# A change to a kernel

A Trainium2 kernel in raw Bass. Each change is traced through the code before it is run; then its result is given, and at the end why.

## The inputs

From the reference program:

~~~python
D_MODEL = 1024
BATCH = 1
SEQ = 1024
DEPTH = 1
DEC_BATCH = 8
DEC_SEQ = 16
PAST_LEN = 512
CHUNK = 64
RMS_EPS = 1e-6
L2_EPS = 1e-6
A_HEADS = 8
A_HEAD_DIM = 64
A_WIDTH = A_HEADS * A_HEAD_DIM
A_PREV_CHUNKS = 8
A_REACH = A_PREV_CHUNKS * CHUNK
A_BAND = A_REACH + CHUNK
MAX_REL = 128
B_HEADS = 4
B_DK = 128
B_DV = 128
B_KW = B_HEADS * B_DK
B_VW = B_HEADS * B_DV
B_CONV_CH = 2 * B_KW + B_VW
CONV_WIDTH = 4
D_FF = 4 * D_MODEL
IN_SPLIT_SIZES = (A_WIDTH, A_WIDTH, A_WIDTH, B_CONV_CH, B_VW, B_HEADS, B_HEADS, D_MODEL, D_MODEL)
IN_COLS = sum(IN_SPLIT_SIZES)
kernel_name = "hybrid_chunkband_attn_gated_deltanet_step"
_drawn_inputs = setup_inputs
def setup_inputs(seed: int = 0) -> dict:
    key = jax.random.key(seed)
    ks = jax.random.split(key, 24)
    f32 = jnp.float32
    cache_len = min(A_REACH, PAST_LEN)
    def nrm(k, shape, scale):
        return jax.random.normal(k, shape, f32) * scale
    def gain(k, shape):
        return 1.0 + 0.02 * jax.random.normal(k, shape, f32)
    return {
        'x_prompt': nrm(ks[0], (BATCH, SEQ, D_MODEL), 1.0),
        'x_sample': nrm(ks[1], (DEC_BATCH, DEC_SEQ, D_MODEL), 1.0),
        'cache_attn_k': nrm(ks[2], (DEPTH, DEC_BATCH, cache_len, A_HEADS, A_HEAD_DIM), 1.0),
        'cache_attn_v': nrm(ks[3], (DEPTH, DEC_BATCH, cache_len, A_HEADS, A_HEAD_DIM), 1.0),
        'state_conv': nrm(ks[4], (DEPTH, DEC_BATCH, CONV_WIDTH - 1, B_CONV_CH), 1.0),
        'state_delta': nrm(ks[5], (DEPTH, DEC_BATCH, B_HEADS, B_DK, B_DV), B_DK ** -0.5),
        'norm_mix_pre': gain(ks[6], (DEPTH, D_MODEL)),
        'w_in': nrm(ks[7], (DEPTH, D_MODEL, IN_COLS), D_MODEL ** -0.5),
        'rel_bias': nrm(ks[8], (DEPTH, A_HEADS, 2 * MAX_REL + 1), 0.2),
        'conv_w': nrm(ks[9], (DEPTH, CONV_WIDTH, B_CONV_CH), CONV_WIDTH ** -0.5),
        'a_log': jnp.log(jax.random.uniform(ks[10], (DEPTH, B_HEADS), f32, 1.0, 16.0)),
        'dt_bias': nrm(ks[11], (DEPTH, B_HEADS), 0.1),
        'delta_norm_w': gain(ks[12], (DEPTH, B_DV)),
        'w_proj_a': nrm(ks[13], (DEPTH, A_WIDTH, D_MODEL), A_WIDTH ** -0.5),
        'w_proj_b': nrm(ks[14], (DEPTH, B_VW, D_MODEL), B_VW ** -0.5),
        'w_out': nrm(ks[15], (DEPTH, D_MODEL, D_MODEL), D_MODEL ** -0.5),
        'norm_mix_post': gain(ks[16], (DEPTH, D_MODEL)),
        'norm_mlp_pre': gain(ks[17], (DEPTH, D_MODEL)),
        'w_up': nrm(ks[18], (DEPTH, D_MODEL, D_FF), D_MODEL ** -0.5),
        'w_down': nrm(ks[19], (DEPTH, D_FF, D_MODEL), D_FF ** -0.5),
        'norm_mlp_post': gain(ks[20], (DEPTH, D_MODEL)),
    }
def setup_inputs(seed=0):
    import zlib
    import numpy as np
    out = dict(_drawn_inputs(seed))
    spreads = {}
    factors = {'dt_bias': 3.915,
     'delta_norm_w': 37.28,
     'norm_mix_post': 10.265,
     'norm_mlp_pre': 37.399,
     'norm_mlp_post': 64.425,
     'rel_bias': 6.114,
     'cache_attn_k': 3.377}
    for name, (base, spread) in spreads.items():
        noise = np.random.default_rng([zlib.crc32(name.encode()), seed]).standard_normal(out[name].shape)
        drawn = base * np.exp(spread * noise) if base else spread * noise
        out[name] = __import__('jax').numpy.asarray(drawn.astype(out[name].dtype))
    for name, factor in factors.items():
        out[name] = (out[name] * factor).astype(out[name].dtype)
    return out
~~~

## The kernel

This version passes the check below. Parts that the changes do not touch are left out, as marked.

~~~python
import math
from contextlib import ExitStack
import concourse.bass as bass
from concourse import mybir
ALU = mybir.AluOpType
ACT = mybir.ActivationFunctionType
AX = mybir.AxisListType
F32 = mybir.dt.float32
F32R = mybir.dt.float32r
P = 128
D = 1024
DC = D // P
TP = 1024
NB, TS = 8, 16
T = TP + NB * TS
NT = T // P
NPT = TP // P
TG, NTG = 384, T // 384
AH, AD = 8, 64
AW = AH * AD
REACH = 512
NR = 128
HB, DK = 4, 128
CW = 4
CONV = 3 * HB * DK
CC = CONV // P
FF = 4 * D
EPS = 1e-6
NEG = -1.0e30
COL_Z = 3 * AW + CONV
COL_AB = COL_Z + HB * DK
COL_GATE = COL_AB + 2 * HB
# ... lines 33 to 38 stand in the diff
    shape = list(a.shape)
    shape[at] = n
# ... lines 41 to 43 left out
def sems(env, tag, *names):
    made = [env.nc.alloc_semaphore(name=f"{tag}_{n}") for n in names]
    env.sems += made
    return made
def clear_sems(env):
    env.nc.clear_and_free_semaphores(env.sems)
    env.nc.all_engine_barrier()
    env.sems = []
def weight_pipe(env, tag, memory):
    w = Env()
    w.raw, w.hi, w.lo = memory
    w.landed = sems(env, tag, *[f"w_landed{i}" for i in range(WRING)])
    w.hi_made, w.lo_made, w.prod = sems(env, tag, "w_hi_made", "w_lo_made", "prod")
    return w
def slab_memory(env, tag, c):
    return [[c.enter_context(env.nc.sbuf_tensor(f"{tag}_{kind}{i}", [P, DC, P], dt)) for i in range(WRING)]
            for kind, dt in (("w_raw", F32), ("w_hi", F32R), ("w_lo", F32R))]
def load_slab(sp, w, i, s, src):
    sp.wait_ge(w.lo_made, 2 * i + s + 1)
    sp.dma_start(w.raw[s][:, :, :], src).then_inc(w.landed[s], 16)
def split_hi(act, w, i, s, last=None):
    act.wait_ge(w.landed[s], 16 * i + 16)
    act.wait_ge(*(last or (w.prod, NTG * (2 * i + s + 1))))
    act.activation(w.hi[s][:, :, :], w.raw[s][:, :, :], ACT.Copy).then_inc(w.hi_made, 1)
def split_lo(pool, w, i, s):
# ... lines 69 to 80 stand in the diff
    return pool.affine_select(out=out, in_=out, compare_op=op, fill=fill, base=base,
                              pattern=pattern, channel_multiplier=cm)
def stage_norm_in(env):
    nc, I = env.nc, env.inp
    squared, rooted, inv, diag_made, turned, gained, hi_made, lo_even, lo_odd, const, st_turned, st_copied, vec, gain_in = sems(
        env, "n", "squared", "rooted", "inv", "diag_made", "turned", "gained", "hi_made", "lo_even", "lo_odd",
        "const", "st_turned", "st_copied", "vec", "gain_in")
    xl = sems(env, "n", *[f"x_landed{t}" for t in range(NT)])
    wab_clear, = sems(env, "n", "wab_clear")
    RING, HRING = 4, 6
    with ExitStack() as c:
# ... lines 92 to 98 left out
        st = c.enter_context(nc.sbuf_tensor("n_state", [NB * (CW - 1), CONV], F32))
        own = [c.enter_context(nc.psum_tensor(f"n_ps{i}", [P, 512], F32)) for i in range(2)]
        banks = [own[0], own[1], env.ps[NTG - 1], env.ps[2 * NTG - 1]]
        ps = [bank[:, :].rearrange("p (k t) -> p k t", t=P) for bank in banks]
# ... lines 103 to 108 left out
        w = env.w_in_pipe
        w_in = I["w_in"].rearrange("l (c p) n -> p (l c) n", p=P)
# ... lines 111 to 117 stand in the diff
        def gain(dve, g):
            dve.wait_ge(turned, g + 1)
# ... lines 120 to 198 left out
        def _(pool):
# ... lines 200 to 215 left out
            pool.sem_inc(w.lo_made, WRING)
# ... lines 217 to 219 left out
                    split_lo(pool, w, 0, SLAB_AT.index(t + 1))
        @block.tensor
# ... lines 222 to 236 stand in the diff
                pe.wait_ge(diag_made, t + 1)
                for g in (2 * t, 2 * t + 1):
# ... lines 239 to 258 left out
def stage_in_proj(env):
    nc, I = env.nc, env.inp
    with ExitStack() as c:
        w = env.w_in_pipe
        free, out_s0, out_s1, ab_made, conv_in, conv_y, conv_c, silued, tail, halo = sems(
            env, "i", "free", "sent0", "sent1", "ab_made", "conv_in", "conv_y", "conv_c", "silued", "tail", "halo")
        ab_rows, ab_read, gated, gact = sems(env, "i", "ab_rows", "ab_rows_read", "gates_dve", "gates_act")
        sent = (out_s0, out_s1)
        env.proj_sent = [(sem, 16 * (sum(NSLAB) // 2) + 16) for sem in sent]
        prod = w.prod
        wab, ab_land = env.wab, env.ab_land
        at = env.arena
# ... lines 271 to 275 left out
        st = [staged(f"i_out{i}", [P, T]) for i in range(2)]
# ... lines 277 to 279 left out
        ps = env.ps
# ... lines 281 to 287 left out
        block = c.enter_context(nc.Block())
        NA, NZ = 3 * AW // P, COL_Z // P
# ... lines 290 to 296 stand in the diff
                for s in range(2):
                    load_slab(sp, w, i, s, w_in[:, :, bass.ds((2 * i + s) * P, P)])
            for s in range(2):
                sp.wait_ge(sent[s], 16 * (NA // 2) + 16)
            for dst, row, sem in ((env.v, 2 * AW, env.v_in), (env.q, 0, env.qk_in), (env.k, AW, env.qk_in)):
# ... lines 302 to 312 left out
        def store(act, i, s):
            act.dma_start(env.proj[bass.ds((2 * i + s) * P, P), :], st[s][:, :]).then_inc(sent[s], 16)
        @block.scalar
        def _(act):
            for s in range(2):
                split_hi(act, w, 1, s)
                act.wait_ge(free, 3 * s + 3 + CREDIT)
                act.dma_start(env.proj[s * P:(s + 1) * P, :], st[s][:, :]).then_inc(sent[s], 16)
# ... lines 321 to 324 left out
            act.activation(sp_e[:, :, :], sp_e[:, :, :], ACT.Exp, scale=-1.0).then_inc(gact, 1)
            act.wait_ge(gact, 3)
# ... lines 327 to 332 stand in the diff
                        split_hi(act, w, i + 1, s)
                        evacuated(i, s)
                        store(act, i, s)
            plain(1, NA // 2)
            with act.Fori(NA // 2, NZ // 2) as i:
                for s in range(2):
# ... lines 339 to 341 left out
                    act.wait_ge(sent[s], 16 * i + 16)
# ... lines 343 to 345 left out
            with act.Fori(NZ // 2, NZ // 2 + 2) as i:
                for s in range(2):
                    split_hi(act, w, i + 1, s)
                    evacuated(i, s)
                    act.wait_ge(sent[s], 16 * i + 16)
# ... lines 351 to 360 stand in the diff
        def _(dve):
            dve.sem_inc(free, CREDIT)
            for s in range(2):
                dve.sem_inc(sent[s], 16)
# ... lines 365 to 369 left out
            for s in range(2):
                for g in range(NTG):
                    dve.wait_ge(prod, 3 * s + g + 1 + CREDIT)
# ... lines 373 to 377 left out
            for x in range(2):
                part = slice(64 * x, 64 * x + 64)
# ... lines 380 to 390 left out
            step(dve.scalar_tensor_tensor(out=sp_e[:, :, :], in0=sp_m[:, :, :], scalar=2.0, in1=at_[:, :, :],
                                          op0=ALU.mult, op1=ALU.subtract))
            dve.wait_ge(gact, 4)
# ... lines 394 to 409 stand in the diff
                    n = 2 * i + s - NA
                    cc = n
# ... lines 412 to 415 left out
                    for g in range(NTG):
                        m = 3 * (2 * i + s) + g
                        dve.wait_ge(prod, m + 1 + CREDIT)
# ... lines 419 to 453 left out
            with dve.Fori(NZ // 2, NZ // 2 + 2) as i:
                for s in range(2):
                    dve.wait_ge(silued, 2 * i + s - NA + 1)
# ... lines 457 to 463 stand in the diff
            for g in range(NTG):
# ... lines 465 to 473 stand in the diff
                first = TP + 64 * n if n < 2 else 64 * (n - 2)
                for x in range(2):
# ... lines 476 to 490 stand in the diff
    KEYS = 5 * P
    STEP = AH + 1
    NU = NPT * STEP
# ... lines 494 to 502 stand in the diff
        env, "a", "ext_made", "pre_made", "pre_read_act", "pre_read_dve", "bias_made", "saved")
    s_made, s_read, s_part, p_made, p_scaled = sems(
        env, "a", "s_made", "s_read", "s_part", "p_made", "p_scaled")
    tr_made, tr_read, av_made, av_read, r_made, qd_made, tk_made, tk_read = sems(
        env, "a", "tr_made", "tr_read", "av_made", "av_read", "r_made", "qd_made", "tk_made", "tk_read")
    with ExitStack() as c:
        def sb(name, shape):
            return c.enter_context(nc.sbuf_tensor("a_" + name, shape, F32))
        q, k, v = env.q, env.k, env.v
        vt = sb("v_tok", [P, NT, AW])
        k_out = nc.alloc_sbuf_tensor_at("a_k_out", [P, NT - NPT // 2, AW], F32, offset=env.ob_at)
        tail_out = nc.alloc_sbuf_tensor_at("a_tail_out", [ROWS, CONV], F32,
                                           offset=env.ob_at + 4 * (NT - NPT // 2) * AW)
        bias = sb("bias", [P, AH, KEYS])
        FAR = KEYS - 2 * P
        bias_s = sb("bias_s", [P, REACH + TS])
        bias_own = sb("bias_own", [P, 2 * P - TS])
        rb = sb("rb", [AH, 2 * NR + 1])
        spare = env.ob_at + 4 * (NT - NPT // 2) * AW + 4 * CONV
# ... lines 522 to 531 stand in the diff
            f"a_s{i}", [P, KEYS], F32, offset=late + 4 * KEYS * (i - 3)) for i in range(SR)]
        assert late + 8 * KEYS + 8 * P <= env.c_at + 16 * T
        nmax, rsum, rinv = sb("nmax", [P, SR]), sb("rsum", [P, SR]), sb("rinv", [P, SR])
        part = sb("part", [P, 1])
# ... lines 536 to 551 stand in the diff
            return b * STEP + AH
        def keys_of(u):
# ... lines 554 to 559 stand in the diff
            return keys_of(u)[2] if prompt(u) else 5
        def tiles(u):
            return sum(1 + (blocks(n) > 4) for n in range(u))
        def group(u):
            return 5 * (u // STEP) + u % STEP // 2
# ... lines 565 to 572 left out
        STEPS = NU + 8
        side = {j: n for n, j in enumerate(j for st in range(STEPS) for j in side_jobs(st))}
        @block.sync
        def _(sp):
            sp.dma_start(rb[:, :], I["rel_bias"].rearrange("l h r -> (l h) r")).then_inc(rb_in, 16)
            sp.wait_ge(ext_made, 2)
            sp.dma_start(scratch, ext[:, :]).then_inc(ext_out, 16)
# ... lines 580 to 599 stand in the diff
            for name, src in (("k", k_out[:, 0:half, :]), ("v", vt[:, half:NPT, :])):
                sp.dma_start(O_[f"prompt_{name}"].rearrange("l a (t p) h d -> p (l a t) (h d)", p=P),
                             src).then_inc(saved, 16)
            for name, src in (("k", k_out[:, half, :]), ("v", vt[:, NPT, :])):
                sp.dma_start(O_[f"sample_{name}"].rearrange("l b t h d -> (l b t) (h d)"),
                             src).then_inc(saved, 16)
            sp.dma_start(O_["prompt_conv"].rearrange("l a w c -> (l a w) c"),
# ... lines 607 to 619 stand in the diff
            done = 0
            def step(ins):
# ... lines 622 to 653 left out
            for x in range(2):
                part = slice(64 * x, 64 * x + 64)
# ... lines 656 to 664 left out
            step(pool.tensor_copy(bias[:, :, 0:FAR], bc(bias[:, :, FAR], 2, FAR)))
            pool.memset(bias[64:P, :, 0:64], NEG).then_inc(far_made, 1)
# ... lines 667 to 672 stand in the diff
            bank = banks[n % 4]
            if kind == "v":
# ... lines 675 to 683 left out
        def _(act):
            for n in range(0, NPRE, 2):
                pre_read(act, n, lambda d, x: act.activation(d, x, ACT.Copy), pre_a)
            def turned(u):
                act.wait_ge(tr_made, tiles(u) + 1)
                if u == AH + 2:
                    act.wait_ge(saved, 16 * 6)
                if u >= 4:
                    act.wait_ge(av_made, group(u - 4) + 1)
                n = min(blocks(u), 4) * P
                act.activation(turned_p(u)[:, 0:n], TR[:, 0:n], ACT.Copy).then_inc(tr_read, 1)
# ... lines 695 to 700 stand in the diff
                if kind == "X":
                    stood = TK[:, 0:P].rearrange("p (j w q) -> p j w q", w=2, q=TS)
                    act.activation(env.oa[0:64, :, TP + TS * x:TP + TS * (x + 1)], stood[0:64, :, 0, :], ACT.Copy)
                    act.activation(env.oa[64:P, :, TP + TS * x:TP + TS * (x + 1)], stood[64:P, :, 1, :], ACT.Copy
# ... lines 705 to 713 stand in the diff
                if st < NU:
                    n = keys_of(st)[2] * P if prompt(st) else KEYS
                    act.wait_ge(s_read, st + 1)
                    if st >= SR:
                        act.wait_ge(r_made, st - SR + 1)
                    x = s[st % SR][:, 0:n]
                    act.activation(x, x, ACT.Exp, scale=-1.0, bias=nmax[:, st % SR:st % SR + 1],
# ... lines 721 to 726 stand in the diff
            dve.tensor_scalar(ext[:, 0:2 * P], rb[:, 1:2 * NR + 1], 1.0 / SC, None, ALU.mult).then_inc(ext_made, 1)
            dve.tensor_scalar(ext[:, 2 * P:3 * P], rb[:, 2 * NR:2 * NR + 1].to_broadcast([AH, P]), 1.0 / SC, None, ALU.mult
                              ).then_inc(ext_made, 1)
            for i in range(2):
                dve.memset(qd[i][:, :, :], 0.0).then_inc(qd_made, 1)
            dve.memset(bias_own[:, :], NEG).then_inc(bias_made, 1)
# ... lines 733 to 736 left out
            dve.memset(bias[0:64, :, KEYS - 64:], NEG).then_inc(bias_made, 1)
            dve.wait_ge(bias_made, 2)
# ... lines 739 to 745 stand in the diff
                    dve.wait_ge(p_made, u - SR + 1)
                least = nmax[:, r:r + 1]
                if prompt(u):
                    b, h, n, _ = keys_of(u)
# ... lines 750 to 769 stand in the diff
                dve.wait_ge(p_made, u + 1)
# ... lines 771 to 776 left out
            def out(u):
                dve.wait_ge(av_made, group(u) + 1)
                if prompt(u):
# ... lines 780 to 783 left out
                    dve.tensor_copy(env.oa[:, h // 2, b * P:(b + 1) * P], O[:, 0:P]).then_inc(av_read, 1)
                else:
# ... lines 786 to 791 stand in the diff
                    if prompt(st):
                        soft(st + 1)
                if st + 1 < NU and not prompt(st + 1):
# ... lines 795 to 797 left out
                    if b >= 2:
                        dve.wait_ge(s_made, stream(b - 2) + 1)
# ... lines 800 to 805 left out
                if 0 <= u < NU and (u % STEP % 2 or not prompt(u)):
                    out(u)
# ... lines 808 to 813 stand in the diff
                if n >= 4:
# ... lines 815 to 834 left out
            def scores_pair(u):
# ... lines 836 to 859 stand in the diff
                if u:
# ... lines 861 to 869 left out
            def side_turn(j):
                kind, x = j
                if side[j]:
                    pe.wait_ge(tk_read, side[j])
                if kind == "X":
                    pe.wait_ge(av_read, group(stream(x)) + 1)
# ... lines 876 to 884 stand in the diff
                pe.wait_ge(tr_read, tiles(u + 2))
                if u:
                    pe.wait_ge(av_read, group(u))
                b, h, n, k0 = keys_of(u)
# ... lines 889 to 893 left out
                last.then_inc(av_made, 1)
            def values_stream(u):
# ... lines 896 to 917 stand in the diff
                        values_stream(u)
                    elif u % STEP % 2:
# ... lines 920 to 922 left out
def stage_delta(env):
    nc, I, O_ = env.nc, env.inp, env.out
# ... lines 925 to 936 left out
    STEPS = ["pair", "turn", "x0", "x0t"] + [f"{j}{x}" for j in range(1, len(LEVELS)) for x in "ab"] + ["solve"]
# ... lines 938 to 940 left out
        at = 0 if len(ns) == 4 or g + 1 == NG else 2
# ... lines 942 to 977 left out
        last = GROUPS[-1]
# ... lines 979 to 983 left out
        kind, n, s = item
# ... lines 985 to 998 left out
        for kind in ("grp", "prep", "scan", "heads", "fin"):
# ... lines 1000 to 1004 left out
        for kind in ("grp", "prep", "scan", "heads", "fin"):
# ... lines 1006 to 1018 left out
    z_in, sq_made, gates, gsum, gexp, cleared, dstep, osq, own, sent, mem4_made = sems(
        env, "d", "z_landed", "sq_made", "gates", "gate_sums", "gate_exps", "cleared", "dstep", "o_squared",
        "state_sent", "states_sent", "member4")
    st_l, = sems(env, "d", "states_landed")
    ahead0, ahead1, ahead_hi = sems(env, "d", "slab0_landed", "slab1_landed", "slab0_hi")
    with ExitStack() as c:
        def sb(name, shape):
            return c.enter_context(nc.sbuf_tensor("d_" + name, shape, F32))
# ... lines 1027 to 1037 left out
        KQ = [sb(f"kq{i}", [P, 2, 2, L]) for i in range(4)]
# ... lines 1039 to 1047 left out
        S, Sd = sb("state", [P, 2, 2, P]), sb("state_decayed", [P, 2, 2, P])
# ... lines 1049 to 1623 left out
def stage_tail(env):
    nc, I, O_ = env.nc, env.inp, env.out
# ... lines 1626 to 1647 left out
    hi_made, lo_made = sems(env, "t", "slab_hi", "slab_lo")
# ... lines 1649 to 1661 left out
    sq3, root3, inv3, y3_made, out_pool, out_dve, sent, base3, gained3 = sems(
        env, "t", "acc_squared", "root3", "inv3", "y3_made", "out_pool", "out_dve", "sent", "last_mean", "last_gained")
    with ExitStack() as c:
        where = env.tail_at
        def at(name, shape, dt=F32, offset=None):
# ... lines 1667 to 1671 left out
        both = env.both
# ... lines 1673 to 1729 left out
        def group(g):
            return slice(g * TG, (g + 1) * TG)
# ... lines 1732 to 1755 left out
            def gates(i):
                m, g = MSTEP[i]
                if i >= G4:
                    sp.wait_ge(ml_made, i - G4 + 1)
                row = (NSLAB[0] + m) * P
                for k in range(2):
                    sp.dma_start(gate[i % G4][:, k, :], env.proj[row + k * D:row + k * D + P, group(g)]
                                 ).then_inc(g_in[i % G4], 16)
# ... lines 1764 to 2125 left out
        def _(pe):
# ... lines 2127 to 2199 left out
            def row_pair(i, d, first, last):
# ... lines 2201 to 2203 left out
                for a in range(2):
                    h, lo = (flat(x) for x in made_in(("d", i, a)))
# ... lines 2206 to 2249 left out
def build(nc, inp, out):
    with ExitStack() as ctx:
        env = Env()
        env.nc, env.inp, env.out, env.sems = nc, inp, out, []
        def sb(name, shape, dt=F32, c=ctx):
            return c.enter_context(nc.sbuf_tensor(name, shape, dt))
        env.ident = sb("ident", [P, P])
        env.eps = sb("eps", [P, 1])
        env.gains = sb("gains", [P, 1, DC])
        env.proj = nc.dram_tensor("proj", [sum(NSLAB) * P, T], F32).ap()
        env.resid = nc.dram_tensor("resid", [NT, P, D], F32).ap()
        env.arena = (nc.sbuf_base + 31) // 32 * 32
        env.both = sb("oa_ob", [P, DC, T])
        env.oa, env.ob = env.both[:, 0:4, :], env.both[:, 4:8, :]
        env.ob_at = env.arena + DC * T // 2 * 4
        env.tail_at = env.arena + DC * T * 4
        top = nc.sbuf_usable_end // 32 * 32 - 4 * SLAB
        env.raw = [nc.alloc_sbuf_tensor_at(f"t_raw{i}", [P, DC, P], F32, offset=top + i * SLAB) for i in range(2)]
        env.hi0, env.lo0 = (nc.alloc_sbuf_tensor_at(f"t_{kind}0", [P, DC, P], F32R, offset=top + (2 + i) * SLAB)
                            for i, kind in enumerate(("hi", "lo")))
        env.top = top
        with ExitStack() as mix:
# ... lines 2272 to 2286 left out
            env.c0 = nc.alloc_sbuf_tensor_at("d_c0", [P, CC, 256], F32, offset=env.c_at)
            env.conv_tail = sb("conv_tail", [P, CC, (NB + 1) * (CW - 1)], c=mix)
# ... lines 2289 to 2296 stand in the diff
                    env.credit = 2 * NTG
                    env.ps = [xc.enter_context(nc.psum_tensor(f"i_ps{i}", [P, 512], F32)) for i in range(2 * NTG)]
                    stage_norm_in(env)
                    env.q, env.k, env.v = (
                        qkv.enter_context(nc.sbuf_tensor(n, [P, 4, T], F32, side="right")) for n in ("q", "k", "v"))
# ... lines 2302 to 2314 left out
def kernel(**inputs):
# ... lines 2316 to 2321 left out
    for name in _INS:
        a = _np.ascontiguousarray(inputs[name])
        arrays[f"in_{name}"] = a
        inp[name] = nc.dram_tensor(f"in_{name}", a.shape, _mybir.dt.from_np(a.dtype), kind="ExternalInput").ap()
# ... lines 2326 to 2330 left out
~~~

## The check

Each version is built for the chip and then run in the instruction-level simulator with its race detector on. The run must end, and the outputs must be finite and agree with the reference within bounds. A version can fail by a data race, a semaphore race, a deadlock, NaN or inf, wrong values, a read of memory that it has not written, or a refusal by the build. The simulator fills memory that was never written with NaN and refuses most reads of bytes that still belong to an earlier tile.

## Change 1, to the kernel above

~~~diff
--- before.py
+++ after.py
@@ -33,6 +33,7 @@
 NSLAB = (COL_AB // P, 2 * D // P)
 LEVELS = (1, 2, 4, 8, 16, 32)
 WRING = 2
+KEPT = T - TG
 SLAB = 4 * DC * P
 def bc(ap, at, n):
     a = ap.unsqueeze(at)
@@ -69,12 +70,12 @@
     pool.wait_ge(w.hi_made, 2 * i + s + 1)
     pool.tensor_tensor(w.lo[s][:, :, :], w.raw[s][:, :, :], w.hi[s][:, :, :].bitcast(F32),
                        ALU.subtract).then_inc(w.lo_made, 1)
-def slab_products(pe, w, s, x_hi, x_lo, out, chunks, tokens):
+def slab_products(pe, w, s, x_hi, x_lo, out, chunks):
     n = 3 * len(chunks)
     k = 0
     for c in chunks:
         for a, b in ((w.lo, x_hi), (w.hi, x_lo), (w.hi, x_hi)):
-            last = pe.matmul(out, a[s][:, c, :], b[:, c, tokens], start=k == 0, stop=k == n - 1)
+            last = pe.matmul(out, a[s][:, c, :], b[:, c, :], start=k == 0, stop=k == n - 1)
             k += 1
     return last
 def select(pool, out, pattern, base, cm, fill=0.0, op=ALU.is_ge):
@@ -111,7 +112,8 @@
         AHEAD = 2
         SLAB_AT = (4, 5)
         def out_of(x_part, g):
-            return x_part[:, 4 * (g % 2):4 * (g % 2) + 4, (g // 2) * P:(g // 2 + 1) * P]
+            t = g // 2
+            return x_part[t // 3][:, 4 * (g % 2):4 * (g % 2) + 4, t % 3 * P:(t % 3 + 1) * P]
         def split(act, g):
             act.wait_ge(gained, g + 1)
             act.activation(out_of(env.x_hi, g), h[:, g % HRING, :, :], ACT.Copy).then_inc(hi_made, 1)
@@ -222,15 +224,14 @@
         def _(pe):
             pe.sem_inc(w.prod, env.credit)
             def products(sl, g, part):
-                tokens = slice(g * TG, (g + 1) * TG)
                 if part == 0:
                     pe.wait_ge(w.lo_made, sl + 1 + WRING)
                     pe.wait_ge(lo_even, NTG * (g + 1))
                     pe.wait_ge(lo_odd, NTG * (g + 1))
                 for cc in range(part * DC // 2, (part + 1) * DC // 2):
-                    for a, b in ((w.lo, env.x_hi), (w.hi, env.x_lo), (w.hi, env.x_hi)):
-                        last = pe.matmul(env.ps[NTG * sl + g][:, 0:TG], a[sl][:, cc, :], b[:, cc, tokens],
-                                         start=cc == 0 and a is w.lo, stop=cc == DC - 1 and a is w.hi and b is env.x_hi)
+                    for a, b in ((w.lo, env.x_hi[g]), (w.hi, env.x_lo[g]), (w.hi, env.x_hi[g])):
+                        last = pe.matmul(env.ps[NTG * sl + g][:, 0:TG], a[sl][:, cc, :], b[:, cc, :],
+                                         start=cc == 0 and a is w.lo, stop=cc == DC - 1 and a is w.hi and b is env.x_hi[g])
                 if part == 1:
                     last.then_inc(w.prod, 1)
             for t in range(NT):
@@ -290,7 +291,10 @@
         NS = sum(NSLAB)
         w_in = I["w_in"].rearrange("l (c p) n -> p (l c) n", p=P)
         HALF = NS // 2
+        GATES_AT = NSLAB[0] // 2
         CREDIT = env.credit
+        def counts(g, groups):
+            return NTG - g if g == groups - 1 else 1
         @block.sync
         def _(sp):
             with sp.Fori(1, NSLAB[0] // 2) as i:
@@ -327,6 +331,8 @@
             act.activation(sp_e[:, :, :], sp_e[:, :, :], ACT.Ln, bias=1.0).then_inc(gact, 1)
             def evacuated(i, s):
                 act.wait_ge(free, 3 * (2 * i + s) + 3 + CREDIT)
+            def store_gates(i, s):
+                act.dma_start(env.proj[bass.ds((2 * i + s) * P, P), 0:KEPT], st[s][:, 0:KEPT]).then_inc(sent[s], 16)
             def plain(a, b):
                 with act.Fori(a, b) as i:
                     for s in range(2):
@@ -351,10 +357,14 @@
                     act.activation(st[s][:, :], y[s][:, :], ACT.Silu).then_inc(silued, 1)
                     act.wait_ge(silued, 2 * i + s - NA + 3)
                     store(act, i, s)
-            plain(NZ // 2 + 2, HALF - 1)
+            with act.Fori(GATES_AT, HALF - 1) as i:
+                for s in range(2):
+                    split_hi(act, w, i + 1, s)
+                    evacuated(i, s)
+                    store_gates(i, s)
             for s in range(2):
                 evacuated(HALF - 1, s)
-                store(act, HALF - 1, s)
+                store_gates(HALF - 1, s)
             act.wait_ge(env.v_in, 16)
             act.wait_ge(env.qk_in, 32)
         @block.vector
@@ -394,16 +404,16 @@
             step(dve.tensor_tensor(sp_m[:, :, :], sp_m[:, :, :], sp_e[:, :, :], ALU.add))
             step(dve.tensor_scalar(sp_m[:, :, :], sp_m[:, :, :], -1.0, None, ALU.mult))
             step(dve.tensor_tensor(env.g[:, :, :], sp_m[:, :, :], bc(env.alog[:, :], 1, 2 * NT), ALU.mult))
-            def plain(a, b):
+            def plain(a, b, groups):
                 with dve.Fori(a, b) as i:
                     for s in range(2):
                         dve.wait_ge(sent[s], 16 * i + 16)
-                        for g in range(NTG):
+                        for g in range(groups):
                             m = 3 * (2 * i + s) + g
                             dve.wait_ge(prod, m + 1 + CREDIT)
                             dve.tensor_copy(st[s][:, g * TG:(g + 1) * TG],
-                                            ps[3 * s + g][:, 0:TG]).then_inc(free, 1)
-            plain(1, NA // 2)
+                                            ps[3 * s + g][:, 0:TG]).then_inc(free, counts(g, groups))
+            plain(1, NA // 2, NTG)
             dve.wait_ge(halo, 2)
             with dve.Fori(NA // 2, NZ // 2) as i:
                 for s in range(2):
@@ -457,7 +467,7 @@
                     for g in range(NTG):
                         dve.wait_ge(prod, 3 * (2 * i + s) + g + 1 + CREDIT)
                         dve.tensor_copy(y[s][:, g * TG:(g + 1) * TG], ps[3 * s + g][:, 0:TG]).then_inc(free, 1)
-            plain(NZ // 2 + 2, HALF)
+            plain(GATES_AT, HALF, NTG - 1)
         @block.tensor
         def _(pe):
             pe.wait_ge(ab_land, 16)
@@ -465,9 +475,9 @@
                 if g == 2:
                     pe.wait_ge(ab_read, 2)
                 for k in range(2 * DC):
-                    part = (env.x_lo, env.x_hi)[k // DC]
+                    part = (env.x_lo, env.x_hi)[k // DC][g]
                     last = pe.matmul(rows[g][32 * (k % 4):32 * (k % 4) + 32, 0:TG], wab[:, k % DC, :],
-                                     part[:, k % DC, g * TG:(g + 1) * TG].bitcast(F32), start=k < 4, stop=k >= 2 * DC - 4)
+                                     part[:, k % DC, :].bitcast(F32), start=k < 4, stop=k >= 2 * DC - 4)
                 last.then_inc(ab_rows, 1)
             pe.wait_ge(ab_read, NTG + 1)
             for n in range(2 * NT):
@@ -476,15 +486,17 @@
                     last = pe.matmul(pab[64 * x:64 * x + 64, n, :], ab_row[:, first:first + 64],
                                      strips[:, :], start=True, stop=True)
             last.then_inc(ab_made, 1)
-            with pe.Fori(1, HALF) as i:
-                for s in range(2):
-                    pe.wait_ge(w.lo_made, 2 * i + s + 1 + WRING)
-                    for g in range(NTG):
-                        m = 3 * (2 * i + s) + g
-                        pe.wait_ge(free, m + 1)
-                        last = slab_products(pe, w, s, env.x_hi, env.x_lo, ps[3 * s + g][:, 0:TG],
-                                             range(DC), slice(g * TG, (g + 1) * TG))
-                        last.then_inc(prod, 1)
+            def slabs(a, b, groups):
+                with pe.Fori(a, b) as i:
+                    for s in range(2):
+                        pe.wait_ge(w.lo_made, 2 * i + s + 1 + WRING)
+                        for g in range(groups):
+                            m = 3 * (2 * i + s) + g
+                            pe.wait_ge(free, m + 1)
+                            last = slab_products(pe, w, s, env.x_hi[g], env.x_lo[g], ps[3 * s + g][:, 0:TG], range(DC))
+                            last.then_inc(prod, counts(g, groups))
+            slabs(1, GATES_AT, NTG)
+            slabs(GATES_AT, HALF, NTG - 1)
 def stage_attention(env):
     nc, I, O_ = env.nc, env.inp, env.out
     SC = AD ** -0.5
@@ -494,9 +506,10 @@
     SR = 5
     HIST = CW - 1
     ROWS = (NB + 1) * HIST
-    k_l0, v_l0, k_l1, v_l1 = sems(env, "a", "k_cache_landed0", "v_cache_landed0", "k_cache_landed1",
-                                  "v_cache_landed1")
-    k_landed, v_landed = (k_l0, k_l1), (v_l0, v_l1)
+    k_landed, v_landed = sems(env, "a", "k_cache_landed", "v_cache_landed")
+    w_landed, w_hi_made, w_lo_made, g_prod, g_free, g_sent0, g_sent1 = sems(
+        env, "a", "gate_w_landed", "gate_w_hi", "gate_w_lo", "gate_products", "gate_read", "gates_sent0", "gates_sent1")
+    g_sent = (g_sent0, g_sent1)
     rb_in, ext_out, hank_in, sb_in, picked = sems(env, "a", "rb_in", "ext_out", "hank_in", "sb_in", "picked")
     far_made, = sems(env, "a", "far_made")
     ext_made, pre_made, pre_a, pre_d, bias_made, saved = sems(
@@ -522,10 +535,9 @@
         ext = nc.alloc_sbuf_tensor_at("a_ext", [AH, 3 * P], F32, offset=spare)
         so = nc.alloc_sbuf_tensor_at("a_stream_out", [P, P], F32, offset=spare + 12 * P)
         assert spare + 16 * P <= env.tail_at
-        kc = [sb(f"k_cache{i}", [P, 4, AW]) for i in range(2)]
-        vc = [sb(f"v_cache{i}", [P, 4, AW]) for i in range(2)]
-        kt = [sb(f"k_cache_t{i}", [P, 4, REACH]) for i in range(2)]
-        hank = kt[0][:, :, :].rearrange("p a b -> p (a b)").rearrange("p (h m) -> p h m", m=2 * P)
+        kc, vc = sb("k_cache", [P, 4, AW]), sb("v_cache", [P, 4, AW])
+        kt = sb("k_cache_t", [P, 4, REACH])
+        hank = kt[:, :, :].rearrange("p a b -> p (a b)").rearrange("p (h m) -> p h m", m=2 * P)
         qd = [sb(f"q_diag{i}", [P, 4, 2 * TS]) for i in range(2)]
         late = env.c_at + 4 * CC * 256
         s = [sb(f"s{i}", [P, KEYS]) if i < 3 else nc.alloc_sbuf_tensor_at(
@@ -536,16 +548,27 @@
         pt = [sb(f"p_t{i}", [P, KEYS]) if i < 2 else nc.alloc_sbuf_tensor_at(
             f"a_p_t{i}", [P, KEYS], F32, offset=env.ob_at + 4 * KEYS * (i - 2)) for i in range(4)]
         first_pt = [nc.alloc_sbuf_tensor_at(f"a_first_p_t{i}", [P, P], F32, offset=late + 8 * KEYS + 4 * P * i) for i in range(2)]
-        S = [c.enter_context(nc.psum_tensor(f"a_S{i}", [P, 1024], F32)) for i in range(2)]
+        SB = c.enter_context(nc.psum_tensor("a_S", [P, 1536], F32))
         TR = c.enter_context(nc.psum_tensor("a_TR", [P, 1024], F32))
-        TK, O = (c.enter_context(nc.psum_tensor(f"a_{name}", [P, 512], F32)) for name in ("TK", "O"))
+        TK, O, GP = (c.enter_context(nc.psum_tensor(f"a_{name}", [P, 512], F32)) for name in ("TK", "O", "GP"))
+        NGATE, GSTEPS, GSTART = NSLAB[1], 4, 4
+        w_raw = nc.alloc_sbuf_tensor_at("a_gate_w", [P, DC, P], F32, offset=env.c_at)
+        w_at = (env.c_at + SLAB, env.ob_at + 8 * KEYS)
+        w_hi, w_lo = ([nc.alloc_sbuf_tensor_at(f"a_gate_w_{kind}{i}", [P, DC, P], F32R, offset=w_at[i] + k * SLAB)
+                       for i in range(2)] for k, kind in enumerate(("hi", "lo")))
+        g_out = [nc.alloc_sbuf_tensor_at(f"a_gate_out{i}", [P, TG], F32,
+                                         offset=env.ob_at + 8 * KEYS + 2 * SLAB + 4 * TG * i) for i in range(2)]
+        assert 8 * KEYS + 2 * SLAB + 8 * TG <= 4 * (NT - NPT // 2) * AW + 4 * CONV and 3 * SLAB <= 4 * CC * 256
+        def gate_part(st):
+            n = st - GSTART
+            return divmod(n, GSTEPS) if 0 <= n < NGATE * GSTEPS else (None, None)
         scratch = nc.dram_tensor("bias_ext", [AH, 3 * P], F32).ap()
         overlap = bass.AP(scratch.tensor, 0, [[1, P], [3 * P, AH], [1, 2 * P]])
         block = c.enter_context(nc.Block())
         PRE = ([("v", t) for t in range(NT)] + [("k", t) for t in range(NPT // 2, NT)]
                + [("tail", t) for t in range(CC // 4)] + [("bias", t) for t in range(AH // 2)])
         NPRE = len(PRE)
-        banks = [S[0][:, 0:512], S[0][:, 512:1024], S[1][:, 0:512], S[1][:, 512:1024]]
+        banks = [SB[:, 0:512], SB[:, 512:1024], SB[:, 1024:1536], GP[:, :]]
         def prompt(u):
             return u % STEP < AH
         def stream(b):
@@ -554,6 +577,11 @@
             b, h = divmod(u, STEP)
             n = min(b + 1, 5)
             return b, h, n, (b - n + 1) * P
+        def scores_at(u, a, z):
+            first = 0 if u % 2 == 0 else 1536 - (keys_of(u)[2] * P if prompt(u) else KEYS)
+            return SB[:, first + a:first + z]
+        def stream_scores(u):
+            return (SB[:, 0:REACH], SB[:, REACH:KEYS]) if u % 2 == 0 else (SB[:, 1024:1536], SB[:, 1024 - P:1024])
         def turned_p(u):
             return first_pt[u % 4 - 2] if u < AH and u % 4 > 1 else pt[u % 4]
         def blocks(u):
@@ -580,20 +608,29 @@
             sp.wait_ge(ext_out, 16)
             sp.dma_start(hank, overlap).then_inc(hank_in, 16)
             def load_k(b):
-                if b >= 2:
-                    sp.wait_ge(tk_made, side["K", 4 * (b - 2) + 3] + 1)
-                sp.dma_start(kc[b % 2][:, :, :], I["cache_attn_k"][0, b].rearrange("(t p) h d -> p t (h d)", p=P)
-                             ).then_inc(k_landed[b % 2], 16)
+                if b:
+                    sp.wait_ge(tk_made, side["K", 4 * (b - 1) + 3] + 1)
+                sp.dma_start(kc[:, :, :], I["cache_attn_k"][0, b].rearrange("(t p) h d -> p t (h d)", p=P)
+                             ).then_inc(k_landed, 16)
             def load_v(b):
-                if b >= 2:
-                    sp.wait_ge(av_made, group(stream(b - 2)) + 1)
-                sp.dma_start(vc[b % 2][:, :, :], I["cache_attn_v"][0, b].rearrange("(t p) h d -> p t (h d)", p=P)
-                             ).then_inc(v_landed[b % 2], 16)
-            for b in range(2):
-                load_k(b)
-                load_v(b)
+                if b:
+                    sp.wait_ge(av_made, group(stream(b - 1)) + 1)
+                sp.dma_start(vc[:, :, :], I["cache_attn_v"][0, b].rearrange("(t p) h d -> p t (h d)", p=P)
+                             ).then_inc(v_landed, 16)
+            w_in = I["w_in"].rearrange("l (c p) n -> p (l c) n", p=P)
+            def load_gate_w(n):
+                if n:
+                    sp.wait_ge(w_lo_made, n)
+                sp.dma_start(w_raw[:, :, :], w_in[:, :, COL_GATE + n * P:COL_GATE + (n + 1) * P]).then_inc(w_landed, 16)
+            def store_gate(n):
+                sp.wait_ge(g_free, n + 1)
+                row = (NSLAB[0] + n) * P
+                sp.dma_start(env.proj[row:row + P, KEPT:T], g_out[n % 2][:, :]).then_inc(g_sent[n % 2], 16)
+            load_k(0)
+            load_v(0)
             sp.wait_ge(pre_d, (NPRE) // 2)
             sp.wait_ge(pre_a, (NPRE + 1) // 2)
+            load_gate_w(0)
             for h in range(AH):
                 sp.dma_start(bias_s[h * TS:(h + 1) * TS, FAR:], bias[0:TS, h, FAR:FAR + P + TS]).then_inc(sb_in, 16)
             half = NPT // 2
@@ -607,13 +644,25 @@
                          tail_out[0:HIST, :]).then_inc(saved, 16)
             sp.dma_start(O_["sample_conv"].rearrange("l b w c -> (l b w) c"),
                          tail_out[HIST:ROWS, :]).then_inc(saved, 16)
+            for st in range(STEPS):
+                n, part_ = gate_part(st)
+                if part_ == 0 and n + 1 < NGATE:
+                    load_gate_w(n + 1)
+                if part_ == 2 and n:
+                    store_gate(n - 1)
+                b, h = divmod(st, STEP)
+                if h == 7 and b + 1 < NB:
+                    load_k(b + 1)
+                if h == 5 and 0 < b < NB:
+                    load_v(b)
+            store_gate(NGATE - 1)
+            sp.wait_ge(g_prod, NGATE)
             for a, ts in ((0, TP), (P, 0)):
                 sp.dma_start(env.c0[:, :, a:a + P], env.proj[3 * AW:3 * AW + CONV, ts:ts + P].rearrange(
                     "(c p) t -> p c t", p=P)).then_inc(env.c_in, 16)
-            for b in range(2, NB):
-                load_k(b)
-                load_v(b)
             sp.wait_ge(saved, 16 * 6)
+            for n in range(2):
+                sp.wait_ge(g_sent[n], 16 * len(range(n, NGATE, 2)))
             sp.wait_ge(env.c_in, 32)
         @block.gpsimd
         def _(pool):
@@ -667,6 +716,10 @@
             pool.wait_ge(far_made, 1)
             pool.wait_ge(sb_in, 16 * AH)
             pool.tensor_copy(bias_s[:, 0:FAR], bc(bias_s[:, FAR], 1, FAR)).then_inc(far_made, 1)
+            for n in range(NGATE):
+                pool.wait_ge(w_hi_made, 2 * n + 2)
+                pool.tensor_tensor(w_lo[n % 2][:, :, :], w_raw[:, :, :], w_hi[n % 2][:, :, :].bitcast(F32), ALU.subtract
+                                   ).then_inc(w_lo_made, 1)
         def pre_read(eng, n, copy, sem):
             kind, t = PRE[n]
             eng.wait_ge(pre_made, n + 1)
@@ -695,6 +748,14 @@
                 if blocks(u) > 4:
                     act.wait_ge(tr_made, tiles(u + 1))
                     act.activation(turned_p(u)[:, n:KEYS], TR[:, n:KEYS], ACT.Copy).then_inc(tr_read, 1)
+            def gate_high(n, half):
+                act.wait_ge(w_landed, 16 * n + 16)
+                if n >= 2:
+                    act.wait_ge(g_prod, n - 1)
+                if n == 1:
+                    act.wait_ge(saved, 16 * 6)
+                cs = slice(4 * half, 4 * half + 4)
+                act.activation(w_hi[n % 2][:, cs, :], w_raw[:, cs, :], ACT.Copy).then_inc(w_hi_made, 1)
             def side_out(j):
                 kind, x = j
                 act.wait_ge(tk_made, side[j] + 1)
@@ -705,9 +766,9 @@
                                    ).then_inc(tk_read, 1)
                 else:
                     b, pair = divmod(x, 4)
-                    if b >= 2:
-                        act.wait_ge(s_made, stream(b - 2) + 1)
-                    act.activation(kt[b % 2][:, pair, :], TK[:, :], ACT.Copy).then_inc(tk_read, 1)
+                    if b:
+                        act.wait_ge(s_made, stream(b - 1) + 1)
+                    act.activation(kt[:, pair, :], TK[:, :], ACT.Copy).then_inc(tk_read, 1)
             for st in range(STEPS):
                 if 0 <= st - 3 < NU:
                     turned(st - 3)
@@ -721,6 +782,11 @@
                                    accum_out=rsum[:, st % SR:st % SR + 1]).then_inc(p_made, 1)
                 for j in side_jobs(st):
                     side_out(j)
+                if st in (1, 2):
+                    gate_high(0, st - 1)
+                n, part_ = gate_part(st)
+                if part_ in (2, 3) and n + 1 < NGATE:
+                    gate_high(n + 1, part_ - 2)
         @block.vector
         def _(dve):
             dve.wait_ge(rb_in, 16)
@@ -739,7 +805,7 @@
             n_qd = 2
             def soft(u):
                 r = u % SR
-                x, ps = s[r], S[u % 2]
+                x = s[r]
                 dve.wait_ge(s_made, u + 1)
                 if u >= SR:
                     dve.wait_ge(tr_made, tiles(u - SR + 1))
@@ -750,20 +816,21 @@
                     W = n * P
                     if n > 2:
                         dve.wait_ge(far_made, 1)
-                    dve.tensor_tensor_reduce(x[:, 0:W], ps[:, 0:W], bias[:, h, KEYS - W:], -SC, -NEG, ALU.add, ALU.min,
+                    dve.tensor_tensor_reduce(x[:, 0:W], scores_at(u, 0, W), bias[:, h, KEYS - W:], -SC, -NEG, ALU.add, ALU.min,
                                              least).then_inc(s_read, 1)
                 else:
                     b = u // STEP
+                    cached, own = stream_scores(u)
                     if b == 0:
                         dve.wait_ge(sb_in, 16 * AH)
                         dve.tensor_copy(bias_own[:, P - TS:P], bias_s[:, REACH:]).then_inc(bias_made, 1)
                         dve.wait_ge(far_made, 2)
-                    dve.tensor_tensor_reduce(x[:, 0:REACH], ps[:, 0:REACH], bias_s[:, 0:REACH], -SC, -NEG, ALU.add, ALU.min,
+                    dve.tensor_tensor_reduce(x[:, 0:REACH], cached, bias_s[:, 0:REACH], -SC, -NEG, ALU.add, ALU.min,
                                              part[:, 0:1]).then_inc(s_part, 1)
                     dve.wait_ge(s_part, b + 1)
                     if b == 0:
                         dve.wait_ge(bias_made, 3)
-                    dve.tensor_tensor_reduce(x[:, REACH:KEYS], ps[:, REACH:KEYS], bias_own[:, P - TS - TS * b:2 * P - TS - TS * b], -SC, part[:, 0:1],
+                    dve.tensor_tensor_reduce(x[:, REACH:KEYS], own, bias_own[:, P - TS - TS * b:2 * P - TS - TS * b], -SC, part[:, 0:1],
                                              ALU.add, ALU.min, least).then_inc(s_read, 1)
             def recip(u):
                 r = u % SR
@@ -786,6 +853,13 @@
                     if u >= STEP:
                         dve.wait_ge(tk_made, side["X", u // STEP - 1] + 1)
                     dve.tensor_copy(so[:, :], O[:, 0:P]).then_inc(av_read, 1)
+            def gate_out(n):
+                dve.wait_ge(g_prod, n + 1)
+                if n == 0:
+                    dve.wait_ge(saved, 16 * 6)
+                if n >= 2:
+                    dve.wait_ge(g_sent[n % 2], 16 * (n // 2))
+                dve.tensor_copy(g_out[n % 2][:, :], GP[:, 0:TG]).then_inc(g_free, 1)
             for st in range(STEPS):
                 if st < NU and (st % STEP % 2 == 0 or not prompt(st)):
                     soft(st)
@@ -808,6 +882,9 @@
                 u = st - 1
                 if 0 <= u < NU:
                     recip(u)
+                n, part_ = gate_part(st)
+                if part_ == GSTEPS - 2:
+                    gate_out(n)
         @block.tensor
         def _(pe):
             for n, (kind, t) in enumerate(PRE):
@@ -836,24 +913,28 @@
                 if u:
                     pe.wait_ge(s_read, u)
                 b, h, n, k0 = keys_of(u)
-                for a in range(0, n * P, 512):
-                    z = min(n * P, a + 512)
-                    for i in range(2):
-                        half = slice(AD * i, AD * i + AD)
-                        last = pe.matmul(S[(u + i) % 2][:, a:z], q[half, h // 2, b * P:(b + 1) * P],
-                                         k[half, h // 2, k0 + a:k0 + z], start=True, stop=True)
-                        if z == n * P:
-                            last.then_inc(s_made, 1)
+                W = n * P
+                e = u % 2
+                parts = ((0, 0, W), (1, 0, W)) if n < 5 else ((e, 512, W), (1 - e, P, W), (e, 0, 512), (1 - e, 0, P))
+                for i, a, z in parts:
+                    half = slice(AD * i, AD * i + AD)
+                    last = pe.matmul(scores_at(u + i, a, z), q[half, h // 2, b * P:(b + 1) * P],
+                                     k[half, h // 2, k0 + a:k0 + z], start=True, stop=True)
+                    if n < 5:
+                        last.then_inc(s_made, 1)
+                if n == 5:
+                    last.then_inc(s_made, 2)
             def scores_stream(u):
-                pe.wait_ge(s_read, u - 1)
-                ps, b = S[u % 2], u // STEP
+                pe.wait_ge(s_read, u)
+                b = u // STEP
+                cached, own = stream_scores(u)
                 pe.wait_ge(tk_read, side["K", 4 * b + 3] + 1)
                 pe.wait_ge(qd_made, 2 + 2 * (b + 1))
                 for j in range(4):
-                    pe.matmul(ps[2 * TS * j:2 * TS * (j + 1), 0:REACH], qd[b % 2][:, j, :], kt[b % 2][:, j, :],
+                    pe.matmul(cached[2 * TS * j:2 * TS * (j + 1), :], qd[b % 2][:, j, :], kt[:, j, :],
                               start=True, stop=True)
                 for j in range(4):
-                    last = pe.matmul(ps[2 * TS * j:2 * TS * (j + 1), REACH:KEYS], qd[b % 2][:, j, :], k[:, j, TP:T],
+                    last = pe.matmul(own[2 * TS * j:2 * TS * (j + 1), :], qd[b % 2][:, j, :], k[:, j, TP:T],
                                      start=True, stop=True)
                 last.then_inc(s_made, 1)
             def turn(u):
@@ -876,9 +957,9 @@
                     last = pe.transpose(TK[:, 0:P], so[:, :], env.ident[:, :])
                 else:
                     b, pair = divmod(x, 4)
-                    pe.wait_ge(k_landed[b % 2], 16 * (b // 2 + 1))
+                    pe.wait_ge(k_landed, 16 * (b + 1))
                     for t in range(4):
-                        last = pe.transpose(TK[:, t * P:(t + 1) * P], kc[b % 2][:, t, pair * P:(pair + 1) * P],
+                        last = pe.transpose(TK[:, t * P:(t + 1) * P], kc[:, t, pair * P:(pair + 1) * P],
                                             env.ident[:, :])
                 last.then_inc(tk_made, 1)
             def values_pair(u):
@@ -896,22 +977,39 @@
                 pe.wait_ge(tr_read, tiles(u + 1))
                 pe.wait_ge(av_read, group(u))
                 b = u // STEP
-                pe.wait_ge(v_landed[b % 2], 16 * (b // 2 + 1))
+                pe.wait_ge(v_landed, 16 * (b + 1))
                 for i in range(5):
                     for j in range(4):
-                        vals = vc[b % 2][:, i, j * P:(j + 1) * P] if i < 4 else vt[:, NPT, j * P:(j + 1) * P]
+                        vals = vc[:, i, j * P:(j + 1) * P] if i < 4 else vt[:, NPT, j * P:(j + 1) * P]
                         rows = slice(2 * TS * j, 2 * TS * (j + 1))
                         last = pe.matmul(O[rows, 0:P], pt[u % 4][:, i * P + 2 * TS * j:i * P + 2 * TS * (j + 1)],
                                          vals, start=i == 0, stop=i == 4)
                 last.then_inc(av_made, 1)
+            def gates(n, cc):
+                if cc == 0:
+                    pe.wait_ge(w_lo_made, n + 1)
+                    if n:
+                        pe.wait_ge(g_free, n)
+                h, lo, xh, xl = w_hi[n % 2], w_lo[n % 2], env.x_hi[NTG - 1], env.x_lo[NTG - 1]
+                for a, b in ((lo, xh), (h, xl), (h, xh)):
+                    last = pe.matmul(GP[:, 0:TG], a[:, cc, :], b[:, cc, :],
+                                     start=cc == 0 and a is lo, stop=cc == DC - 1 and a is h and b is xh)
+                if cc == DC - 1:
+                    last.then_inc(g_prod, 1)
             for st in range(STEPS):
+                n, part_ = gate_part(st)
                 if st < NU:
                     if not prompt(st):
                         scores_stream(st)
                     elif st % STEP % 2 == 0:
                         scores_pair(st)
+                if n is not None and part_ < 3:
+                    gates(n, 3 * part_)
                 if 0 <= st - 3 < NU:
                     turn(st - 3)
+                if n is not None:
+                    for cc in range(3 * part_ + 1, min(3 * part_ + 3, DC)):
+                        gates(n, cc)
                 u = st - 5
                 if 0 <= u < NU:
                     if not prompt(u):
@@ -2289,8 +2387,10 @@
             env.ab = sb("ab", [P, 2 * NT, 2, 2], c=mix)
             env.qk_in, env.v_in, env.c_in = sems(env, "a", "qk_in", "v_in", "c_in")
             with ExitStack() as qkv:
+                last_hi, last_lo = (sb(f"x_{kind}{NTG - 1}", [P, DC, TG], F32R, qkv) for kind in ("hi", "lo"))
                 with ExitStack() as xc:
-                    env.x_hi, env.x_lo = sb("x_hi", [P, DC, T], F32R, xc), sb("x_lo", [P, DC, T], F32R, xc)
+                    env.x_hi, env.x_lo = ([sb(f"x_{kind}{g}", [P, DC, TG], F32R, xc) for g in range(NTG - 1)] + [kept]
+                                          for kind, kept in (("hi", last_hi), ("lo", last_lo)))
                     env.wab = sb("w_ab", [P, DC, 32], c=xc)
                     env.w_in_pipe = weight_pipe(env, "i", slab_memory(env, "i", xc))
                     env.ab_land, = sems(env, "i", "ab_land")
~~~

### Trace

1. The hunks in order.
- `KEPT = T - TG` = 768. `slab_products` loses its token slice. `out_of` indexes a list of three [P, 8, 384] tiles. `products` and the `wab` rows take tile g.
- In-projection: `GATES_AT`, `counts`, `store_gates` and `slabs`; gate slabs compute two token groups and store 768 columns.
- Attention semaphores: single `k_landed` and `v_landed`, plus seven gate semaphores.
- SBUF: single `kc`, `vc`, `kt`; `w_raw`, `w_hi`, `w_lo`, `g_out` placed at fixed offsets.
- PSUM: `SB` of 1536 columns and `GP` replace the two `S`; `scores_at` and `stream_scores` index `SB`.
- SP issues loads and stores inside a step loop; Pool, ACT, DVE and PE gain gate work.
- `build` allocates `x_hi2` and `x_lo2` in `qkv`.

2. Tile lists. With NT = 9, t//3 gives 0, 1, 2 and t%3*P gives 0, 128, 256, so tile g holds tokens 384g to 384g+383, the range the old slice took. The identity test `b is env.x_hi[g]` compares the tile object itself, so `stop` still falls on the last product. The left-out writers of the low part are not shown.

3. Gate slab counts. NSLAB = (28, 16), HALF = 22, GATES_AT = 14, and NZ//2 + 2 = 14, so the loops meet. Does `free` still add up? `counts(0, 2)` = 1 and `counts(1, 2)` = 2, three per slab. At slab 28, g = 0, m = 84: PE needs free 85, which with credit 6 is the 79th real increment, slab 26's first read. At slab 30, g = 1, m = 91: the need is 92, real 86; slab 28 gives 85 after g = 0 and 87 after g = 1, so its second read must be done. DVE's wait on `prod` for g = 1 is passed only by the +2 of the second product. `evacuated` needs 3k+3+6, reached at the double increment. `sent` keeps one store per slab, so `proj_sent` holds. Each semaphore has one incrementing engine after the initial credit.

4. Are then_inc amounts of 2 on a matmul or copy legal? The Trainium skill's overview says compute semaphores step by 1, in contrast with 16 for DMA. It gives no refusal, and the code already uses `dve.sem_inc(free, CREDIT)`, a different instruction. This remains a small build risk.

5. PSUM space: SB 3 banks, TR 2, TK, O and GP one each, eight in all. Even scores sit at 0:W, odd at 1536-W:1536. For n = 3, odd is 1152:1536, inside bank 2. For n = 5, even takes 0:640 and odd 896:1536, both with a part in bank 1.

6. Can PE write bank 1 while DVE reads it? For n = 5 the only increment is `last.then_inc(s_made, 2)` after all four matmuls, so neither `soft` begins before both writes end. The next writer is a pair with `pe.wait_ge(s_read, u)` or a stream, whose wait moved from u-1 to u. Every earlier read is then over. For n < 5 the pair uses bank 0 and bank 2 only, so reading the first during the second is clean.

7. Row tiles: heads use partitions 0:64 and 64:128, and the Trainium skill's PSUM page says writes from different row tiles into one bank collide. For u even the order is i=0 bank 1, i=1 bank 2, i=0 bank 0, i=1 bank 1. The two bank 1 writes are separated by two 512-column matmuls, and the last one shares its row tile with the second, so it follows that one in the array; the TensorE page says matmuls complete in order. For u odd the same pattern holds with the halves exchanged. Columns: odd u writes keys 128:640 at 1024:1536 and 0:128 at 896:1024, contiguous for the reader. An odd stream uses 1024:1536 for cached and 896:1024 for own, and reader and writer call the same function.

8. SBUF space. A kept tile is 8*384*4 = 12288 bytes, two are 24576. Removed: one `kc`, one `vc`, one `kt`, 8192 each, 24576. Growth is zero in attention, and the in-projection total is unchanged.

9. Fixed places. SLAB = 4096. `w_raw`, `w_hi[0]`, `w_lo[0]` fill 12288 from `c_at`, exactly 4*12*256; `s3` begins there. From ob_at: `pt2` and `pt3` to 5120, the second pair to 13312, `g_out` to 16384, equal to 10240 + 6144, below `ext`. These bytes hold `k_out` and `tail_out`. `gate_high(1)` and `gate_out(0)` both wait `saved` 96, six DMAs; Pool's `w_lo[1]` follows through `w_hi_made`. `c0` is loaded after `g_prod` 16, which follows every reader of the three slabs.

10. Gate pipeline. n = 0: SP loads after both `pre` waits, ACT splits at steps 1 and 2, Pool subtracts, PE starts at step 4. That chain also covers the last evacuation of `banks[3]`, now GP. n = 2: ACT waits g_prod 1, so slab 0's products are over before `w_hi[0]` changes. cc runs 0; 1, 2; then 3; 4, 5; then 6; 7; part 3 does none. `g_out[0]` at n = 2 waits `g_sent` 16; store 0 is issued at step 10, the wait stands at step 14. The last gate ends at step 66 of 80.

11. Could the steps form a cycle? For n of 1 and more, PE at step 4n+4 needs Pool's slab n, fed by ACT at 4n+2 and 4n+3, whose exponents need only scores through 4n+3. SP must have issued that load at step 4n; its waits before are on earlier steps. `load_v(b)` at 9b+5 waits the stream value of b-1, at PE step 9b+4. `load_k(b+1)` at 9b+7 waits the last K transpose of b, which must precede PE step 9b+8; gates up to that step were loaded from steps at most 9b+4. No cycle appears.

12. Single `kt`: ACT waits `s_made` of stream(b-1) before overwriting, and PE reads after `tk_read`. Were the K jobs of b placed before step 9b-1, this would hang; `side_jobs` is left out, so nothing can be charged there. `kc` is protected by `tk_made`, `vc` by `av_made`. `hank` in `kt` is replaced only from the first K job on, as for buffer 0 earlier.

13. DRAM: the in-projection stores columns 0:768 of gate rows, attention 768:1152 at row (28+n)*128; SP waits 128 on each `g_sent`, 8 stores each, before its block ends.

14. Weighing: nothing printed fails. The riskiest new access is the shared bank 1, closed by `last.then_inc(s_made, 2)` together with `pe.wait_ge(s_read, u)`. The residue is the unseen `side_jobs` placement, which would mean a hang, and the increment of 2. The forecast is a pass.

Verdict before the run: it passes the check (chance of passing: 80 in 100).

### Result

The version failed with a data race.

~~~text
PsumBankConflict: PSUM bank conflict (core 0): PE WRITE(a_S) and the earlier PE WRITE(a_S) both use PSUM bank 1, partitions 0-31, and nothing orders them: the earlier instruction is PE instruction #3571 and engine PE is only synchronized with PE instructions through #3558. PSUM collision: two Tensor Engine matmuls from different row tiles (stationary operands at SBUF partitions 0 and 64, tiling mode 64x128) write the same PSUM bank quadrant (partitions 0-127 and 0-127) without ordering. The PE array runs different row tiles of one tiling mode concurrently; on trn2 this is NRT error 1004 (PSUM_COLLISION) at 4 or more fp32 columns per matmul and silently wrong sums at 1-2 columns.
Prior Instruction I-4531 :  PE Matmult wait:S[a_s_read]>=36 out=[dt.float32@a_S_set+512:[[1536, 128], [1, 128]]] in=[dt.float32@k_set+512:[[4608, 64], [1, 128]], dt.float32@q_set+512:[[4608, 64], [1, 128]]] start_tensor_calc=True stop_tensor_calc=True tile_size=(64, 128) tile_position=(0, 0) 
Current Instruction I-4534 :  PE Matmult out=[dt.float32@a_S_set+896:[[1536, 128], [1, 128]]] in=[dt.float32@k_set+294912:[[4608, 64], [1, 128]], dt.float32@q_set+295424:[[4608, 64], [1, 128]]] start_tensor_calc=True stop_tensor_calc=True tile_size=(64, 128) tile_position=(64, 0)  update:S[a_s_made]+=2
~~~

## Trying a fix

I-4531 writes `a_S` from column 512 with tile_position (0, 0), after `s_read` 36; I-4534 writes from 896 with (64, 0) and adds 2 to `s_made`. Both columns lie in bank 1. They are the first and last entries of the n = 5 `parts` at u = 36: head 36 puts keys 512:640 at 512:640, head 37 puts keys 0:128 at 1536 - 640 = 896. The change's overlapping `scores_at` layout brings this about. Two matmuls between them leave queue order only; PE is synchronized through #3558, before #3571. The repair must make the last write wait for the first's completion. A semaphore of its own does so, while `s_made` keeps both readers out until all four writes end. Odd u exchanges the halves and needs the same wait.

~~~diff
--- before.py
+++ after.py
@@ -513,4 +513,5 @@
     rb_in, ext_out, hank_in, sb_in, picked = sems(env, "a", "rb_in", "ext_out", "hank_in", "sb_in", "picked")
     far_made, = sems(env, "a", "far_made")
+    s_split, = sems(env, "a", "s_split")
     ext_made, pre_made, pre_a, pre_d, bias_made, saved = sems(
         env, "a", "ext_made", "pre_made", "pre_read_act", "pre_read_dve", "bias_made", "saved")
@@ -917,5 +918,7 @@
                 e = u % 2
                 parts = ((0, 0, W), (1, 0, W)) if n < 5 else ((e, 512, W), (1 - e, P, W), (e, 0, 512), (1 - e, 0, P))
-                for i, a, z in parts:
+                for at_part, (i, a, z) in enumerate(parts):
+                    if n == 5 and at_part == 3:
+                        pe.wait_ge(s_split, 4 * (b - 4) + h // 2 + 1)
                     half = slice(AD * i, AD * i + AD)
                     last = pe.matmul(scores_at(u + i, a, z), q[half, h // 2, b * P:(b + 1) * P],
@@ -923,4 +926,6 @@
                     if n < 5:
                         last.then_inc(s_made, 1)
+                    elif at_part == 0:
+                        last.then_inc(s_split, 1)
                 if n == 5:
                     last.then_inc(s_made, 2)
~~~

The last matmul now starts after the first has completed, for either parity. Five-block pairs occur at b = 4 to 7 with h = 0, 2, 4, 6, so the waits count 1 to 16, each right after its own increment; no cycle arises. Bank 0 and bank 2 have one writer per pair, and `s_read` separates pairs. One semaphore is added. Steps after 36 have not been seen running, so a later fault in the streams, gates or tail remains possible. Chance of passing: 85 in 100.

The patched version passed the check.

The run confirms that the added wait removes the collision and that no second fault shows in the simulator; the patched version was not run on a chip. It cures the fault and gives up only the freedom of the fourth matmul to overlap the first.

Two wordings need correction. "head 36" and "head 37" are u = 36 and 37, heads 0 and 1. "each right after its own increment" is false: two matmuls stand between.

## Why change 1 failed

The PSUM page gives the deciding rule: different row tiles may not write one bank at the same time, and software must synchronize them. Before the change, `S[(u + i) % 2]` gave each half two banks of its own, and `pe.wait_ge(s_read, u)` separated successive pairs.

On a chip the outcome is not run. The TensorE page reports in-order starts and ends, and a 512-column matmul in row tile 64 sits between, so actual overlap is doubtful; the message and the PSUM page treat the unordered pair as a collision.

The trace in hindsight. Step 7 found the exact pair and wrongly closed it: "The two bank 1 writes are separated by two 512-column matmuls, and the last one shares its row tile with the second". It took in-order completion and distance on the queue for synchronization. The printed `parts` loop holds no wait, so the step should have left the pair open.

Step 14 repeated the error by naming `last.then_inc(s_made, 2)` and `pe.wait_ge(s_read, u)` as the closing lines. The first tells DVE that scores are ready; the second orders this pair after earlier reads. Neither orders the first matmul against the fourth, so step 6 settles only DVE against PE.

Step 4's doubt about an increment of 2 is settled for the build and simulator: the patched version keeps it and passes. Step 12's possible hang over `side_jobs` does not occur in the patched version.

To carry over. When a change lets matmuls of different row tiles (here operands at partitions 0 and 64) write into one PSUM bank, list the bank and the output partitions of every matmul. Where two row tiles of one tiling mode write the same bank and 32-partition quadrant, require a wait, direct or through another engine, or an explicit drain that puts the later write after the completion of the earlier one. PE queue order and intervening matmuls do not satisfy this check.
